# A change to a kernel

A Trainium2 kernel in raw Bass. Each change is traced through the code before it is run; then its result is given, and at the end why.

## The inputs

From the reference program:

~~~python
D_MODEL = 1024
BATCH = 1
SEQ = 1024
DEPTH = 1
DEC_BATCH = 8
DEC_SEQ = 8
PAST_LEN = 8192
PAGE_SIZE = 128
RET_HEADS = 8
RET_DK = 64
RET_DV = D_MODEL // RET_HEADS
RET_CHUNK = 128
ROPE_BASE = 10000.0
LRU_WIDTH = D_MODEL
LRU_BLOCKS = 16
LRU_BW = LRU_WIDTH // LRU_BLOCKS
CONV_W = 4
LRU_C = 8.0
PEER_HEADS = 8
PEER_NKEYS = 128
PEER_N = PEER_NKEYS * PEER_NKEYS
PEER_DKEY = 256
PEER_HALF = PEER_DKEY // 2
PEER_TOPK = 16
PEER_BLOCK = 128
Q_W = RET_HEADS * RET_DK
V_W = RET_HEADS * RET_DV
IN_WIDTH = 2 * Q_W + 2 * V_W + 2 * LRU_WIDTH + 2 * D_MODEL
EPS = 1e-6
kernel_name = "hybrid_retention_rglru_peer_adaln_step"
F32 = jnp.float32
_drawn_inputs = setup_inputs
def setup_inputs(seed: int = 0) -> dict:
    key = jax.random.key(seed)
    ks = jax.random.split(key, 32)
    nrm = lambda k, shape, s: jax.random.normal(k, shape, F32) * s
    gain = lambda k, shape: 1.0 + 0.05 * jax.random.normal(k, shape, F32)
    a0 = jax.random.uniform(ks[17], (DEPTH, LRU_WIDTH), F32, minval=0.9, maxval=0.999)
    return {
        "x_prompt": nrm(ks[0], (BATCH, SEQ, D_MODEL), 1.0),
        "x_sample": nrm(ks[1], (DEC_BATCH, DEC_SEQ, D_MODEL), 1.0),
        "c_prompt": nrm(ks[2], (BATCH, D_MODEL), 1.0),
        "c_sample": nrm(ks[3], (DEC_BATCH, D_MODEL), 1.0),
        "state_ret": nrm(ks[4], (DEPTH, DEC_BATCH, RET_HEADS, RET_DK, RET_DV), 0.5),
        "state_lru": nrm(ks[5], (DEPTH, DEC_BATCH, LRU_WIDTH), 0.5),
        "state_conv": nrm(ks[6], (DEPTH, DEC_BATCH, CONV_W - 1, LRU_WIDTH), 1.0),
        "w_ada": nrm(ks[7], (DEPTH, D_MODEL, 6 * D_MODEL), 0.5 * D_MODEL ** -0.5),
        "b_ada": nrm(ks[8], (DEPTH, 6 * D_MODEL), 0.01),
        "norm1_w": gain(ks[9], (DEPTH, D_MODEL)),
        "w_in": nrm(ks[10], (DEPTH, D_MODEL, IN_WIDTH), D_MODEL ** -0.5),
        "ret_gn_w": gain(ks[11], (DEPTH, V_W)),
        "conv_w": nrm(ks[12], (DEPTH, CONV_W, LRU_WIDTH), CONV_W ** -0.5),
        "conv_b": nrm(ks[13], (DEPTH, LRU_WIDTH), 0.01),
        "lru_wa": nrm(ks[14], (DEPTH, LRU_BLOCKS, LRU_BW, LRU_BW), LRU_BW ** -0.5),
        "lru_ba": nrm(ks[15], (DEPTH, LRU_WIDTH), 0.01),
        "lru_wx": nrm(ks[16], (DEPTH, LRU_BLOCKS, LRU_BW, LRU_BW), LRU_BW ** -0.5),
        "lru_bx": nrm(ks[18], (DEPTH, LRU_WIDTH), 0.01),
        "lru_lambda": jnp.log(a0) - jnp.log1p(-a0),
        "w_out": nrm(ks[19], (DEPTH, D_MODEL, D_MODEL), D_MODEL ** -0.5),
        "norm2_w": gain(ks[20], (DEPTH, D_MODEL)),
        "peer_wq": nrm(ks[21], (DEPTH, D_MODEL, PEER_HEADS * PEER_DKEY), D_MODEL ** -0.5),
        "peer_k1": nrm(ks[22], (DEPTH, PEER_NKEYS, PEER_HALF), PEER_HALF ** -0.5),
        "peer_k2": nrm(ks[23], (DEPTH, PEER_NKEYS, PEER_HALF), PEER_HALF ** -0.5),
        "peer_u": nrm(ks[24], (DEPTH, PEER_N, D_MODEL), D_MODEL ** -0.5),
        "peer_v": nrm(ks[25], (DEPTH, PEER_N, D_MODEL), 1.0),
        "final_norm_w": gain(ks[26], (D_MODEL,)),
    }
def setup_inputs(seed=0):
    import zlib
    import numpy as np
    out = dict(_drawn_inputs(seed))
    spreads = {}
    factors = {'ret_gn_w': 3.738, 'lru_ba': 24.815, 'lru_bx': 8.0}
    for name, (base, spread) in spreads.items():
        noise = np.random.default_rng([zlib.crc32(name.encode()), seed]).standard_normal(out[name].shape)
        drawn = base * np.exp(spread * noise) if base else spread * noise
        out[name] = __import__('jax').numpy.asarray(drawn.astype(out[name].dtype))
    for name, factor in factors.items():
        out[name] = (out[name] * factor).astype(out[name].dtype)
    return out
~~~

## The kernel

This version passes the check below. Parts that the changes do not touch are left out, as marked.

~~~python
import math
from contextlib import ExitStack
import numpy as np
import concourse.bass as bass
from concourse import mybir
F32 = mybir.dt.float32
U32 = mybir.dt.uint32
BF16 = mybir.dt.bfloat16
ALU = mybir.AluOpType
ACT = mybir.ActivationFunctionType
AX = mybir.AxisListType.X
P = 128
D = 1024
KC = D // P
SEQ = 1024
NB, NS = 8, 8
TS = NB * NS
T = SEQ + TS
NT = SEQ // P + 1
TPAD = NT * P
H = 8
DK = 64
CONV = 4
HIST = CONV - 1
FIRST = 2 * P
LATER = SEQ - FIRST
TA = FIRST + TS
CW = DK + DK + P
TOPK = 16
NKEY = 128
EPS = 1e-6
PAST = 8192
CUT = LATER // 2
BANK = 512
STAIRS = ((0, 1, 16, 0), (1, 1, 8, 16), (2, 2, 5, 24), (4, 4, 3, 34), (8, 8, 1, 46))
NCAND = 54
ID_STEP = 2 * NKEY * NKEY
ADA_W = 512
ADA_CH = ADA_W // P
COLS = 4
ROWS = 32 * (COLS - 1) + 1 + NB
NSLAB = 6 * D // ADA_W
EARLY = (2, 3, 0, 1)
NMOD = 6 * KC
SH1, SC1, G1, SH2, SC2, G2 = 0, 8, 16, 24, 32, 40
V_N1, V_N2, V_GN, V_CB, V_CW, V_BA, V_BX, V_LAM, V_FN, NVEC = 0, 1, 2, 3, 4, 8, 9, 10, 11, 12
LOW = -3.0e38
GT = 2 * P
NGRP = SEQ // GT
SG = 0
XG = ((0, GT + TS), (GT + TS, GT), (2 * GT + TS, GT), (3 * GT + TS, GT))
PW = 2 * NKEY
HK = NKEY // 2
VB, SB, VD = 4, 4, 6
QB = P // SB
TURN_AT = 8
EB = 4
NSU = H // 2
NUNIT = NGRP * H + NSU
NDG = NGRP - 1
SAMPLE = NT - 1
NPIECE = 16
LOW_K = 3
LINKS = 13
TKU = 17
FIRST_Q, LAST_Q = -2, 4 * NDG - 3
TILES = (0, SAMPLE) + tuple(range(1, NT - 1))
SLOTS = 14
ORDER = (0, 1, 8, 2, 3, 4, 5, 6, 7)
def width(t):
    return TS if t == SAMPLE else P
def job_starts():
    at, dot0, sum0 = 0, {}, {}
    for t in TILES:
        dot0[t] = at
        at += width(t)
        if t == 1:
            sum0[SAMPLE] = at
            at += width(SAMPLE)
    for t in (NT - 3, NT - 2):
        sum0[t] = at
# ... lines 82 to 88 stand in the diff
HALF_B, END_B = 160, 350
def on_pe(n):
    return n >= PE_FROM and (n - SUM6) % 3 == 2
def pe_jobs(lo, hi):
    return [n for n in range(lo, hi) if on_pe(n)]
def pe_before(n):
    return len(pe_jobs(PE_FROM, n))
def row_slot(n):
    return n % VD if n < WIDE else (n - WIDE) % VW
def row_uses():
    last, uses = {}, []
    for n in range(NJOB):
        before = last.get(row_slot(n))
        uses.append((1 if before is None else uses[before][0] + 1, before))
        last[row_slot(n)] = n
    return uses
ROW_USES = row_uses()
def stages():
# ... lines 107 to 115 stand in the diff
    return rows
def steps(row):
    _, n0, n1, m0, m1, count = row
    first, pieces = int(m0 * NPIECE), int((m1 - m0) * NPIECE)
    for j in range(count):
        yield (range(first + pieces * j // count, first + pieces * (j + 1) // count),
               range(n0 + (n1 - n0) * j // count, n0 + (n1 - n0) * (j + 1) // count))
def placed():
    done, read = [], []
    for row in stages():
        for pieces, cols in steps(row):
            for x in pieces:
                if x % NPIECE == NPIECE - 1:
                    done.append(cols.start)
                if x % NPIECE == 9:
                    read.append(cols.start)
    return done, read
def tables():
    t = np.zeros((TPAD,), np.float32)
    t[:SEQ] = np.arange(SEQ)
    t[SEQ:T] = PAST + np.arange(TS) % NS
    half = DK // 2
    inv = np.power(np.float32(10000.0), -np.arange(half, dtype=np.float32) / np.float32(half)).astype(np.float32)
    ang = (t[:, None] * inv[None]).astype(np.float32).astype(np.float64)
    cos, sin = np.cos(ang), np.sin(ang)
    rope_c = np.concatenate([cos, cos], 1).reshape(NT, P, DK)[list(ORDER)].transpose(1, 0, 2)
    rope_s = np.concatenate([-sin, sin], 1).reshape(NT, P, DK)[list(ORDER)].transpose(1, 0, 2)
    lg = np.log1p(-np.exp2(-5.0 - np.arange(H)))
    n = np.arange(P)
    diff = n[None, :] - n[:, None]
    mask = np.where(diff[None] >= 0, np.exp(np.maximum(diff, 0)[None] * lg[:, None, None]), 0.0)
    m = np.arange(TS)
    sdiff = m[None, :] - m[:, None]
    same = (m[None, :] // NS == m[:, None] // NS) & (sdiff >= 0)
    smask = np.where(same[None], np.exp(np.maximum(sdiff, 0)[None] * lg[:, None, None]), 0.0)
    xi = np.exp((n[None, :] + 1.0) * lg[:, None])
    scale = DK ** -0.5
    zeta = np.exp((P - 1.0 - n[:, None]) * lg[None]) * scale
    szeta = np.exp((NS - 1.0 - (m % NS)[:, None, None]) * lg[None, :, None]) * scale
    szeta = szeta * (m[:, None, None] // NS == np.arange(NB)[None, None, :])
    gch = np.stack([np.exp(P * lg), np.exp(NS * lg)])
    place = np.stack([np.arange(TOPK), np.arange(TOPK)])
    for i0, ni, nj, p0 in STAIRS:
        place[0, i0:i0 + ni] = p0 + nj * np.arange(ni)
    place = place * ID_STEP
    c = {
        "rope_c": rope_c, "rope_s": rope_s,
        "dmask": mask.transpose(1, 0, 2), "smask": smask.transpose(1, 0, 2),
        "xi": np.broadcast_to(xi[None], (DK, H, P)),
        "zeta": zeta, "szeta": szeta,
        "gch": np.broadcast_to(gch[None], (P, 2, H)),
        "ident": np.eye(P),
        "iota": np.broadcast_to(np.arange(P)[None], (P, P)),
        "place": np.broadcast_to(place[None], (P, 2, TOPK)),
    }
    return {k: np.ascontiguousarray(v, dtype=np.float32) for k, v in c.items()}
class Half:
    def __init__(self, sample):
        self.sample = sample
        self.base = 0 if sample else H
        self.n = FIRST if sample else LATER
        self.nt = self.n // P
        self.cols = TA if sample else LATER
        self.tiles = self.nt + 1 if sample else self.nt
        self.rope0 = 0 if sample else FIRST // P + 1
        self.quads = ((0, 2),) if sample else ((0, 4), (4, 6))
        self.low, self.high = ((0, 2), (2, 3)) if sample else self.quads
        self.slices = ((0, TA),) if sample else ((0, CUT), (CUT, LATER))
        self.nst, self.nvar = (10, 1) if sample else (10, 2)
        self.st0, self.sf0, self.sd0 = (0, 0, 0) if sample else (11 * H, 10 * H, H)
        self.so0, self.so = (0, 32) if sample else (32 * H, 16)
        self.lead = 0 if sample else 1
class Chain:
    def __init__(self, eng, sem):
        self.eng, self.sem, self.base, self.k, self.off = eng, sem, 0, 0, None
    def __call__(self, ins):
        self.k += 1
        ins.then_inc(self.sem, 1)
        at = self.base + self.k
        self.eng.wait_ge(self.sem, at if self.off is None else self.off + at)
# ... lines 196 to 198 left out
    def end(self, n):
# ... lines 200 to 203 left out
def program(nc, I, O, S):
# ... lines 205 to 221 left out
    with ctx:
# ... lines 223 to 232 left out
        W = sb(ctx, "W", [P, NKEY, GT])
# ... lines 234 to 241 left out
        bump, top = [0], [NKEY * GT]
# ... lines 243 to 255 left out
        vbuf = sb(ctx, "vbuf", [P, VB, D])
# ... lines 257 to 269 left out
        iota4 = sb(ctx, "iota4", [P, NKEY, 2], BF16)
        oh2 = sb(ctx, "oh2", [P, 2, SB, NKEY], BF16)
# ... lines 272 to 294 left out
        bump[0] = NKEY * GT - 3520
        top_wo = bump[0]
        rope_c, rope_s = early_tile([P, NT, DK]), early_tile([P, NT, DK])
# ... lines 298 to 505 left out
        def half_tiles(z):
# ... lines 507 to 524 left out
            else:
                assert bump[0] <= top_wo - 2 * NKEY
# ... lines 527 to 544 left out
        keys = carve(flat, top_wo - 2 * NKEY, [P, 2, NKEY])
        assert 9 * D + 2 * XW + after_wo <= top_wo - 2 * NKEY
# ... lines 547 to 1061 left out
        with nc.Block() as block:
# ... lines 1063 to 1091 left out
            def _(v):
# ... lines 1093 to 1108 left out
                dl_.end(H)
# ... lines 1110 to 1123 left out
        acc = {SAMPLE: htok[:, 0, :], NT - 3: htok[:, 1, :], NT - 2: htok[:, 0, :]}
# ... lines 1125 to 1137 left out
        sum_bank = {NT - 3: scat, NT - 2: [vflat[:, i * BANK:(i + 1) * BANK] for i in range(2)]}
# ... lines 1139 to 1144 left out
        h_in, v_in = [sem("h_in0"), sem("h_in1")], [sem(f"v_in{i}") for i in range(VB)]
# ... lines 1146 to 1179 left out
        def job(n):
            for t in TILES:
                if DOT0[t] <= n < DOT0[t] + width(t):
                    return "dot", t, n - DOT0[t]
# ... lines 1184 to 1189 left out
            return 8 * (g + 1) + (1 if g >= SG else 0)
        def x2_begin(g):
            return 8 * g + (1 if g > SG else 0)
        def turn_bank(g, t):
            return vflat[:, 0:D] if g > 1 else vflat[:, t * D:(t + 1) * D]
        first_scat = [vflat[:, (2 + h) * BANK:(2 + h) * BANK + SB * HK] for h in range(2)]
        def turns(g, t):
            return 2 * g + t + (1 if g > SG else 0)
        HN_OUT = {2: 48, 3: 16, 4: 64, 5: 32, 6: 80, 7: 48, 8: 32}
        with nc.Block() as block:
            @block.sync
            def _(sp):
                def wq_load(j):
                    if j >= 4:
                        sp.wait_ge(q_ps, j - 3)
                    sp.dma_start(wq[j % 4][:, :, :].rearrange("p k n -> p (k n)"), I["wq"][j % (2 * H)]).then_inc(wq_in[j % 4], 16)
                def x2_store(g):
                    c0, n = XG[g]
                    sp.wait_ge(x2_ready, x2_end(g))
                    sp.dma_start(S["x2"][:, :, c0:c0 + n].rearrange("k p t -> p k t"), x2T[g][:, :, 0:n]).then_inc(x2_out, 16)
                def h_load(t):
                    sp.wait_ge(hn_out[t % 2], HN_OUT[t])
                    home = (t + 1) % 2
                    if t == 3:
                        sp.wait_ge(sum_out, 16)
                    else:
                        sp.wait_ge(used, SUM0[SAMPLE] if t == 2 else DOT0[t - 1])
                    sp.dma_start(htok[:, home, :], S["hn2"][t]).then_inc(h_in[home], 16)
                def v_stream(g, lo, hi):
                    with sp.Fori(lo, hi) as i:
                        for s in range(VB):
                            sp.wait_ge(v_used, g * NKEY + i * VB + (s + 1))
                            sp.dma_start(vbuf[:, s, :], I["peer_v"][bass.ds((i * VB + s) * P, P), :]).then_inc(v_in[s], 16)
                def x3_load(g):
                    c0 = XG[g][0]
                    sp.dma_start(x3[:, :, :], S["x2"][:, :, c0:c0 + GT].rearrange("k p t -> p k t")).then_inc(x2g_in, 16)
                def y_store(g):
                    sp.wait_ge(y_ready, g + 1)
                    sp.dma_start(O["y"][:, :, g * GT:(g + 1) * GT].rearrange("k p t -> p k t"), x3[:, :, :]).then_inc(y_out, 16)
                sp.dma_start(keys[:, :, :], I["keys"]).then_inc(small_in, 16)
                for j in range(3):
                    wq_load(j)
                sp.wait_ge(o2_ready, x2_end(0))
                wq_load(3)
                x2_store(0)
                for j in range(6):
                    w_in_load(sp, 0, j)
                sp.wait_ge(wab_clear, 1)
                wab_load(sp, 0)
                for j in range(4, 16):
                    wq_load(j)
                sp.wait_ge(q_ps, 16)
                sp.wait_ge(tr_ready, 3)
                sp.wait_ge(s_ps, H + NSU)
                sp.wait_ge(x2_out, 16)
                carry_load(sp, 0)
                with sp.Fori(0, H - 1) as f:
                    mix_sync(sp, zB, f, False)
                mix_sync(sp, zB, H - 1, True)
                sp.dma_start(O["conv"], convo[:, :, :]).then_inc(lo_out, 16)
                sp.dma_start(O["lru"], lruo[:, :, :]).then_inc(lo_out, 16)
                sp.wait_ge(st_out, 32 + 48 * H)
                sp.wait_ge(mg_out, 16 + 32 * H)
                mg_load(sp, 2, H - 1, H, mg_in[0])
                for j in range(16, 20):
                    wq_load(j)
                sp.wait_ge(o2_ready, x2_end(1))
                x_load(sp, 2)
                mg_load(sp, 3, 0, H, mg_in[1])
                x2_store(1)
                x_load(sp, 3)
                x2_store(2)
                x2_store(3)
                for j in range(20, 36):
                    wq_load(j)
                h_load(2)
                for j in range(36, 64):
                    wq_load(j)
                for u in range(2):
                    sp.wait_ge(hn_out[u], HN_OUT[6 + u])
# ... lines 1270 to 1276 stand in the diff
                    h_load(2 * g + 3)
                    v_stream(g, 0, cut)
                    if g < NDG - 1:
                        h_load(2 * g + 4)
                    else:
                        sp.wait_ge(idx_ready, NUNIT)
                        sp.dma_start(spare, S["sums"]).then_inc(sum_out, 16)
                        sp.dma_start(xs, S["x2"][:, :, FIRST:TA].rearrange("k p t -> p k t")).then_inc(xs_in, 16)
                    if g:
                        v_stream(g, cut, end - 5)
                        y_store(g - 1)
                        v_stream(g, end - 5, end - 2)
                        sp.wait_ge(y_out, g * 16)
                        x3_load(g)
                        v_stream(g, end - 2, end)
                    else:
                        v_stream(g, cut, end)
                sp.wait_ge(sample_step, SCALED)
                sp.dma_start(O["y"][:, :, SEQ:T].rearrange("k p t -> p k t"), xs).then_inc(xs_in, 16)
                y_store(NDG - 1)
                sp.wait_ge(y_out, NDG * 16)
                x3_load(NDG)
                sp.wait_ge(y_ready, NDG + 1)
                sp.dma_start(O["y"][:, :, NDG * GT:NDG * GT + P].rearrange("k p t -> p k t"), x3[:, :, 0:P]).then_inc(y_out, 16)
                for n in range(2):
                    ks = slice(n * KC // 2, (n + 1) * KC // 2)
                    sp.wait_ge(y_ready, NDG + 2 + n)
                    sp.dma_start(O["y"][ks, :, NDG * GT + P:SEQ].rearrange("k p t -> p k t"), x3[:, ks, P:GT]).then_inc(y_out, 16)
                sp.wait_ge(y_out, 16 * NDG + 48)
                sp.wait_ge(xs_in, 32)
            @block.gpsimd
            def _(g):
                def gather(n):
                    s = row_slot(n)
                    kind, t, col = job(n)
                    slot, u = picks_of(t)
                    if kind == "dot" and col % TOPK == 0 and (t == SAMPLE or t % 2 == 0):
                        g.wait_ge(idx_ready, unit_at(NGRP if t == SAMPLE else t // 2, col // TOPK) + 1)
                    if kind == "sum" and t == SAMPLE and col == 0:
                        g.wait_ge(sidx_ready, 1)
                    if n == WIDE:
                        g.wait_ge(v_used, (NDG - 1) * NKEY + VB + HK)
                    before = ROW_USES[n][1]
                    if before is not None and on_pe(before):
                        g.wait_ge(dg_used, DG0 + pe_before(before) + 1)
                    elif before is not None:
                        g.wait_ge(used, by_vector(before) + 1)
                    hold(g)
                    table = I["peer_u"] if kind == "dot" else I["peer_v"]
                    picked = sidx[:, col:col + 1] if kind == "sum" and t == SAMPLE else eidx[:, slot, u, col:col + 1]
                    g.indirect_dma_start(row_of[s], None, table[:, :], bass.IndirectOffsetOnAxis(ap=picked, axis=0)).then_inc(landed[s], 16)
                def reload(m):
                    at, n = spilled(m), unit(m)[2] * PW
                    g.wait_ge(tk, (m - 2) * TKU + 10)
                    g.wait_ge(sp_out[at % 2], 16 * (at // 2 + 1))
                    g.dma_start(scr[:, m % 2, 0:n], S["sc"][at][:, 0:n]).then_inc(sc_in[m % 2], 16)
                def sample_scores():
                    g.wait_ge(tk, TKU + 10)
                    for u in range(2):
                        g.wait_ge(sp_out[u], 16 * (NSU // 2))
                    g.dma_start(ssc, S["sc"][0:NSU, :, 0:PW].rearrange("j p n -> p j n")).then_inc(ssc_in, 16)
                def sample_rows():
                    g.wait_ge(hn_out[0], HN_OUT[SAMPLE])
                    g.wait_ge(used, DOT0[SAMPLE])
                    g.dma_start(htok[:, 0, :], S["hn2"][SAMPLE]).then_inc(hs_in, 16)
                def reload_at(m):
                    return min(read[m - 2] + 8, done[m - 1] + 1)
                for n in range(NJOB):
                    gather(n)
                    if n == 20:
                        sample_scores()
                    if n == DOT0[SAMPLE] + VD - 2:
                        sample_rows()
                    for m in range(1, NUNIT):
                        if m + 1 >= H + NSU + 2 and m + 1 < NUNIT and n == reload_at(m + 1):
                            reload(m + 1)
            @block.vector
            def _(v):
                dl_(v.tensor_copy(iota4[:, :, :], bc(iota[:, :], 2, [P, NKEY, 2])))
                v.sem_inc(sc_ps, 2)
# ... lines 1357 to 1406 left out
                def piece(x):
# ... lines 1408 to 1411 left out
                    src = src.rearrange("p (t u n) -> p t u n", u=2, n=NKEY)
# ... lines 1413 to 1438 left out
                    elif p == 10:
                        v.wait_ge(tk, at + 10)
                        v.scalar_tensor_tensor(tvf[:, 0, 1, :, :], ti[:, 0, :, :], float(NKEY), bc(place[:, 0, :], 1, [P, 2, TOPK]), ALU.mult, ALU.add)
# ... lines 1442 to 1510 left out
                def picks_low(t):
# ... lines 1512 to 1515 left out
                    dl_(v.tensor_scalar(n[1], e, NKEY - 1, None, ALU.bitwise_and))
# ... lines 1517 to 1570 left out
                def finish(g):
                    v.wait_ge(v_used, g * NKEY + (NKEY + VB))
# ... lines 1573 to 1586 left out
                def tile_finish(e):
# ... lines 1588 to 1590 left out
                    for k in range(KC):
                        if k % COLS == 0:
                            v.wait_ge(et_ready, e * KC // COLS + k // COLS + 1)
                        ins = v.scalar_tensor_tensor(x3[:, k, cols], summed(NT - 3 + e, k), g2T[:, k, 0:1], x3[:, k, cols], ALU.mult, ALU.add)
# ... lines 1595 to 1673 left out
                for n in range(TAIL, NJOB):
                    do_job(n)
                    if n == TAIL + 6:
                        norm(NDG - 2)
                    if n == TAIL + 24:
                        v.tensor_tensor(sel, ident[:, 0:TS], ident[:, TS:P], ALU.add).then_inc(acc_ready, 1)
                    if n == SUM0[NT - 3] + 32:
                        dl_(tile_weights(NT - 2))
                        v.sem_inc(tw_ready, 1)
                    if n == SUM0[NT - 3] + 60:
                        sample_sums()
                    if n == SUM0[NT - 3] + 72:
                        sample_norm()
                    if n == SUM0[NT - 3] + 84:
                        finish(NDG - 1)
                    if n == SUM0[NT - 3] + 96:
                        norm(NDG - 1)
                    if n == SUM0[NT - 3] + P - 1:
                        summed_rows(NT - 3)
                    if n == SUM0[NT - 2] + 24:
                        tile_finish(0)
                    if n == SUM0[NT - 2] + 32:
                        tile_norm(0)
                summed_rows(NT - 2)
# ... lines 1698 to 1700 left out
            def _(act):
# ... lines 1702 to 1754 left out
                def turned_sample():
# ... lines 1756 to 1758 left out
                    for q in range(2):
                        act.dma_start(S["hn2"][NT - 1][q * TS:(q + 1) * TS], stg[0][0:TS, :]).then_inc(hn_out[0], 16)
# ... lines 1761 to 1765 left out
                def gelu(t):
                    n, d = width(t), dots_of(t)
                    act.wait_ge(used, DOT0[t] + n)
                    act.activation(d[:, 0:n], d[:, 0:n], ACT.Gelu_apprx_tanh).then_inc(gelu_ready, 1)
                def hot2(b0, u, i, q):
                    b, h = b0 + i * VB + q, q % 2
                    act.wait_ge(sc_ps, b + 1)
                    act.wait_ge(oh2_ready, b + 1)
                    for n in range(SB):
                        k = i * (VB * SB) + (u * P + q * SB + n)
# ... lines 1776 to 1779 left out
                def evacuate(b0, u, half, i, q, banks=scat):
                    act.wait_ge(sc_ps, b0 + i * VB + (q + 3))
                    act.activation(W[:, half * HK:(half + 1) * HK, bass.ds(i * (VB * SB) + (u * P + q * SB), SB)],
                                   banks[q % 2][:, 0:SB * HK].rearrange("p (t e) -> p e t", t=SB), ACT.Copy).then_inc(w_evac, 1)
                def quarter(i, between=None):
# ... lines 1785 to 1790 left out
                    n = QB // VB
                    for q in range(2):
                        hot2(b0, u, 0, q)
                    for lo, hi in ((0, n // 2), (n // 2, n - 1)):
                        with act.Fori(lo, hi) as k:
                            for q in range(VB):
# ... lines 1797 to 1800 left out
                    for q in range(VB):
# ... lines 1802 to 1856 left out
                def diagonals(lo, hi):
                    for n in pe_jobs(lo, hi):
                        k, (_, t, col) = pe_before(n), job(n)
                        act.wait_ge(tw_ready, TW0 + t - NT + 4)
# ... lines 1861 to 1909 left out
                gelu(NT - 2)
# ... lines 1911 to 1926 left out
            def _(pe):
                pe.sem_inc(v_used, VB)
# ... lines 1929 to 1953 left out
                def scores(m):
                    G, h, nt = unit(m)
                    pe.wait_ge(s_ready, m)
                    if G < NGRP:
                        pe.wait_ge(small_in, 272)
                        pe.wait_ge(qh_ready, 2 * (G * H + h) + 2)
                        for t in range(nt):
                            for u in range(2):
                                lo = t * PW + u * NKEY
                                mm = pe.matmul(tps[:, lo:lo + NKEY], qh[u][:, t * P:(t + 1) * P], keys[:, u, :], start=True, stop=True)
                    else:
                        for u in range(2):
                            lo = (h % 2) * PW + u * NKEY
                            mm = pe.matmul(tps[:, lo:lo + NKEY], qs[:, u, h, :, :].rearrange("p w t -> p (w t)"), keys[:, u, :], start=True, stop=True)
# ... lines 1968 to 2000 left out
                def quarter(i4, scattering, inside=None):
                    g, q4 = divmod(i4, 4)
                    def block_steps(i, clear):
                        for s in range(VB):
                            pe.wait_ge(v_in[s], g * (16 * NKEY // VB) + i * 16 + (q4 * (16 * QB // VB) + 16))
                            e1 = slice(s, s + 1) if clear else bass.ds(i * VB + (q4 * QB + s), 1)
# ... lines 2007 to 2012 left out
                            if scattering:
                                batch(batch0(i4) + i * VB + s, s)
# ... lines 2015 to 2018 left out
                    if inside is not None:
                        hold(pe)
                        with pe.Fori(lo, TURN_AT // VB) as i:
                            block_steps(i, False)
                        lo = TURN_AT // VB
                        inside()
                    hold(pe)
                    with pe.Fori(lo, QB // VB) as i:
                        block_steps(i, False)
                def tile_turn(e):
                    pe.wait_ge(acc_ready, e + 3)
                    hold(pe)
                    for k in range(KC):
                        mm = pe.matmul(summed(NT - 3 + e, k), acc[NT - 3 + e][:, k * P:(k + 1) * P], ident[:, :], start=False, stop=True, skip_group_check=True)
                        if k % COLS == COLS - 1:
                            mm.then_inc(et_ready, 1)
                def weighted_rows(lo, hi):
                    for n in pe_jobs(lo, hi):
                        i, s, (_, t, _) = pe_before(n), row_slot(n), job(n)
                        first = not pe_jobs(max(PE_FROM, SUM0[t]), n)
                        if first and t == NT - 2:
# ... lines 2040 to 2107 left out
                pe.wait_ge(tr_free, NT)
# ... lines 2109 to 2147 left out
SCRATCH = {"mga": (KC, P, TA), "mgb": (KC, P, LATER), "st": (H, DK, P), "x2": (KC, P, T), "hn2": (NT, P, D), "sc": (NUNIT - H, P, 2 * PW), "sums": (P, D)}
def kernel(**inputs):
# ... lines 2150 to 2158 left out
    cuts = [w[:, i * 64:(i + 1) * 64] for i in range(16)]
    rest = [[w[:, 1024 + g * 1024 + f * P:1024 + g * 1024 + (f + 1) * P] for f in range(KC)] for g in range(6)]
    v_, g_ret, x_lru, g_lru, gate_a, gate_b = rest
    w_in = np.stack([np.concatenate([cuts[f], cuts[8 + f], v_[f], x_lru[f], g_lru[f], g_ret[f], gate_a[f], gate_b[f]], axis=1) for f in range(KC)])
# ... lines 2163 to 2189 left out
~~~

## The check

Each version is built for the chip and then run in the instruction-level simulator with its race detector on. The run must end, and the outputs must be finite and agree with the reference within bounds. A version can fail by a data race, a semaphore race, a deadlock, NaN or inf, wrong values, a read of memory that it has not written, or a refusal by the build. The simulator fills memory that was never written with NaN and refuses most reads of bytes that still belong to an earlier tile.

## Change 1, to the kernel above

~~~diff
--- before.py
+++ after.py
@@ -82,7 +82,8 @@
         at += width(t)
     return dot0, sum0, at
 DOT0, SUM0, NJOB = job_starts()
-TAIL = DOT0[NT - 2] + P // 2
+AHEAD = 20
+TAIL = DOT0[NT - 2] + P // 2 + AHEAD
 SUM6, SUM7 = SUM0[NT - 3], SUM0[NT - 2]
 WIDE, VW = TAIL + 24, 11
 PE_FROM, NDIAG = SUM6 + P // 2, 4
@@ -107,9 +108,9 @@
     q = DOT0[2]
     rows = [("p", 0, 0, 0, 4, 4), ("y", 0, 12, 4, 5, 12), ("m", 12, HALF_B, 5, H + NSU, SLOTS * H // 2),
             ("n", HALF_B, END_B, 12, 12, SLOTS * H // 2), ("z", END_B, q, 12, 12, 2 * KC),
-            ("r", q, q, 12, 14, 16), ("s", q, q, 14, 15, 8)]
-    cuts = [q, q + 28, q + 56] + [q + P + 64 * i for i in range(10)]
-    units = [15, 17, 20, 21, 23, 25, 27, 29, 31, 33, 36, 36, 36]
+            ("r", q, q, 12, 14, 16), ("s", q, q + 4, 14, 15, 8)]
+    cuts = [q + 4, q + 36, q + 76] + [q + P + AHEAD + 64 * i for i in range(10)]
+    units = [15, 17, 19.5, 21.5, 23.5, 25.5, 27.625, 29.625, 31.75, 33.875, 36, 36, 36]
     for n, i in enumerate(range(FIRST_Q, LAST_Q + 1)):
         rows.append((i, cuts[n], cuts[n + 1], units[n], units[n + 1], QB))
     assert cuts[-1] == TAIL
@@ -1270,7 +1271,7 @@
                 sp.wait_ge(x2_out, 16 * NGRP)
                 x3_load(0)
                 sp.wait_ge(tk, (H + NSU - 1) * TKU + 10)
-                cut, end = 5 * NKEY // VB // 8, NKEY // VB
+                cut, end = 3 * NKEY // VB // 8, NKEY // VB
                 sp.wait_ge(acc_ready, 1)
                 sp.dma_start(S["sums"], acc[SAMPLE]).then_inc(sum_out, 16)
                 for g in range(NDG):
~~~

### Trace

1. The hunks.
- `AHEAD = 20`: `TAIL` goes from 1088 to 1108, which moves `WIDE` (1112 to 1132) and hence `row_slot`, `ROW_USES` and the `landed` counts.
- `stages()`: row "s" gets columns q to q+4, the quarter cuts shift, and the unit bounds become fractional. This feeds `done`, `read` and `reload_at`, touching `scr`, `tk`, `sc_in` and `idx_ready`.
- Sync queue: `cut` goes from 20 to 12. It places `h_load(2g+4)` and, for the last g, the loads of `spare` and `xs`, within the stream on `v_in` / `v_used`.

2. Job numbers: DOT0 is 0, 128 (sample), 192, 384, 512, 640, 768, 896, 1024; SUM0 is 320 (sample), 1152 and 1280; NJOB is 1408. Cuts are 388, 420, 460, 532, 596, 660, 724, 788, 852, 916, 980, 1044, 1108. The last equals TAIL, so `assert cuts[-1] == TAIL` holds.

3. Do fractional units lose a piece? Every bound times 16 is whole: 19.5 gives 312, 27.625 gives 442, 31.75 gives 508, 33.875 gives 542. `first` and `pieces` are therefore exact and each row begins where the last ended. Row "s" places pieces 224 to 239 in eight steps over columns 384 to 387; empty column ranges are legal. Closed by `steps`.

4. Can a gather wait for an index that comes too late? `gather(384+16h)` needs unit 12+h. Units 12 and 13 end at 384, 14 at 387, 15 at 403, 16 at 419, 17 at 435, 18 at 451 and 19 at 475; the limits are 384, 400, 416, 432, 448, 464, 480 and 496. For tile 4, units 20 to 27 end near 511, 546, 578, 610, 642, 674, 704 and 734, against 640 to 752 in steps of 16. For tile 6, unit 31 ends near 858, 33 near 918 and 35 near 978, against 944, 976 and 1008. All are in time.

5. Can `reload` and the vector queue block each other? `reload_at(14)` = min(392, 385) = 385 and `reload_at(15)` = min(392, 388) = 388. Gather 388 reuses the slot of job 382, which is finished before unit 15 starts at 388. The `tk` wait for unit 13 is met in row "r". In general the reload follows gather `done[m-1] + 1` at the latest, needing job `done[m-1] - 5`. Unit m starts no earlier than `done[m-1]`, so the job precedes it. A middle trip, unit 20: read[18] is about 444, so the reload comes near 452, before 475. The last unit fits the same bound. No cycle.

6. Do weights reach the scatter in time? Two leading quarters and `half` suggest tiles 2 and 3 feed rows 2 and 3, starting at 596 and 660; their dots end at 512 and 640. Tiles 4 and 5 (768, 896) feed rows 6 and 7 (852, 916). The old starts 640 and 896 coincided with the ends; the shift adds 20 jobs of slack. The ScalarE placement is left out; its visible wait `used, DOT0[t] + n` is met earlier relative to the rows.

7. WIDE: `gather(1132)` waits `v_used` 324, meaning 64 blocks of group 2 after the initial VB. That is the end of quarter 9, alongside row 9, which ends at 1108. The row needs only gathers below 1108, so no cycle. Slot 0 was last held by job 1128 and slots 4 and 5 by 1126 and 1127; `ROW_USES[n][1]` yields those and the gather waits on `used`.

8. `cut`: sync stops after 48 blocks. For g=0, `h_load(4)` needs `used` 512, inside row 0 near step 23, while PE has data up to block 48 in row 1. For g=1, 768 lies in row 4 and the stall point in row 5. For g=2, `idx_ready` 36 arrives near 978 and the stall point lies in row 9, past 1044. Each wait ends before the stream starves. Tiles 4 and 6 are loaded near 556 and 812, before 640 and 896. `h_load(7)` comes near 972, before 1024.

9. Are `spare` and `xs` written too early? The preceding stream now proves only `v_used` 304, against 336 before. Their addresses are left out. If they lay in W's first half they would need 324, as WIDE does. The printed guard is `sp.wait_ge(idx_ready, NUNIT)`, which suits memory freed by selection, so no fault is shown.

10. Whether the vector's handling of row "s" executes jobs is left out too; its old column range was empty. Other rows already carry columns through the common `steps`. Tail: `TAIL + 24` = 1132 for `sel` remains before SUM6 = 1152, and `TAIL + 6` precedes `finish(NDG - 1)` at 1236.

11. No printed line gives a fault. The riskiest access is the earlier write of `spare` and `xs`, closed as far as printed by the `idx_ready` wait; the new jobs in row "s" come next. The forecast is a pass, with doubt left for those hidden lines.

Verdict before the run: it passes the check (chance of passing: 77 in 100).

### Result

The version passed the check. It also gave the right result on a Trainium2 chip.

## Why change 1 passed

A near version deadlocked:

~~~text
DeadlockException: Deadlock detected!
simulate(): machine quiescent with 10 timeline(s) still parked — deadlock:
  Core 0: DVE waits for PL, PL waits for DVE.
  The program has branches, so an instruction said to be still to come may never run.
  Core 0: DVE is stuck at I-16055 (CustomDveAnt, kernel.py:1489): landed0 (Sem206) is 2688 and must be >= 2704. PL I-7457 (DMACopy, kernel.py:1328) would add 16, but comes 2 instructions after I-7454, where PL is stuck; 46 more instructions would add to it.
[cut]
~~~

From that version to this one:

~~~diff
--- before.py
+++ after.py
@@ -111,5 +111,5 @@
             ("r", q, q, 12, 14, 16), ("s", q, q + 4, 14, 15, 8)]
     cuts = [q + 4, q + 36, q + 76] + [q + P + AHEAD + 64 * i for i in range(10)]
-    units = [15, 17, 19.25, 21.25, 23.25, 25.25, 27.25, 29, 31, 33, 35, 36, 36]
+    units = [15, 17, 19.5, 21.5, 23.5, 25.5, 27.625, 29.625, 31.75, 33.875, 36, 36, 36]
     for n, i in enumerate(range(FIRST_Q, LAST_Q + 1)):
         rows.append((i, cuts[n], cuts[n + 1], units[n], units[n + 1], QB))
~~~

The rule comes from the code. `gather(896 + 16h)` waits `idx_ready` for selection unit 28+h, so the vector queue must finish that unit's pieces before it reaches that job. Unit 35 is due before job 1008.

The row from 916 to 980 takes 33.875 to 36: 34 pieces in QB = 32 steps. Its last step is j = 31, so unit 35 ends in the step whose columns start at 916 + 62 = 978, thirty jobs early. In the kernel before the change, the row from 896 to 960 took 33 to 36 and its last step began at 958.

The near version put 35 at 980 and 36 at 1044. Its unit 35 ends in the step starting at 980 + 62 = 1042, behind job 1008. Its units 33 and 34 still met 976 and 992.

The message fits exactly. `landed0` at 2688 means 168 gathers into slot 0, jobs 0, 6, ..., 1002. The missing 169th, 2704, is job 1008. DVE waits there for PL's gather, while PL waits for an index that DVE would publish later. The message does not name PL's semaphore; `idx_ready` is likely.

`36` at cut 980 in `units` breaks this cycle.

The trace in hindsight. The forecast was right. Step 4 decides it: unit 35 near 978 against the limit 1008 is the margin whose loss deadlocked the near version. Recounted, its unit ends stand: 403, 419, 435, 451, 475, 511, 546 and onward to 734, 858, 918 and 978. 

Step 11 ranks the earlier writes of `spare` and `xs` as the riskiest access; the near run points instead to the dates of step 4. Steps 6, 9 and 10 rested partly on left-out lines: the ScalarE weights, the buffer addresses and the jobs in row "s". The simulator pass settles those doubts for this kernel and these inputs; the correct chip result supports that run only.

To carry over. When selection work is respread over the job rows of one in-order queue, compute for each unit the column of the step that holds its last piece and compare it with the first job whose gather waits for that unit; check the last unit too.
